# A change to a kernel

A Trainium2 kernel in Tile. Each change is traced through the code before it is run; then its result is given, and at the end why.

## The inputs

From the reference program:

~~~python
D_MODEL = 1024
BATCH = 1
SEQ = 512
DEPTH = 1
CHUNK = 64
PLE_DIM = 256
BRANCH_WIDTH = D_MODEL // 2
N_BRANCH = 4
SG_BLOCK = 128
SG_GROUPS = 4
SG_WIDTH = BRANCH_WIDTH
GLA_HEADS = 4
GLA_DK = 64
GLA_DV = BRANCH_WIDTH // GLA_HEADS
GLA_RANK = 16
GLA_TAU = 16.0
ATT_HEADS = 8
ATT_HD = BRANCH_WIDTH // ATT_HEADS
ATT_BAND = 9
MAX_REL = 256
REL_TABLE = CHUNK + MAX_REL
CONV_WIDTH = BRANCH_WIDTH
CONV_K = 31
D_FF = 4 * D_MODEL
EPS = 1e-6
NEG_INF = -1e30
IN_SPLITS = (SG_WIDTH, SG_WIDTH,
             GLA_HEADS * GLA_DK, GLA_HEADS * GLA_DK, GLA_HEADS * GLA_DV, GLA_HEADS * GLA_DV, GLA_RANK,
             ATT_HEADS * ATT_HD, ATT_HEADS * ATT_HD, ATT_HEADS * ATT_HD,
             CONV_WIDTH, CONV_WIDTH)
IN_COLS = 2 * SG_WIDTH + 2 * GLA_HEADS * GLA_DK + 2 * GLA_HEADS * GLA_DV + GLA_RANK + 3 * ATT_HEADS * ATT_HD + 2 * CONV_WIDTH
kernel_name = "hybrid_gated_branch_streaming_encoder"
_drawn_inputs = setup_inputs
def setup_inputs(seed: int = 0) -> dict:
    key = jax.random.key(seed)
    ks = iter(jax.random.split(key, 40))
    def nrm(shape, scale):
        return scale * jax.random.normal(next(ks), shape, jnp.float32)
    def gain(shape):
        return 1.0 + nrm(shape, 0.05)
    L = DEPTH
    return {
        "x": nrm((BATCH, SEQ, D_MODEL), 1.0),
        "p": nrm((DEPTH, BATCH, SEQ, PLE_DIM), 1.0),
        "norm1_g": gain((L, D_MODEL)),
        "w_in": nrm((L, D_MODEL, IN_COLS), D_MODEL ** -0.5),
        "sg_ln_g": gain((L, SG_WIDTH)),
        "sg_ln_b": nrm((L, SG_WIDTH), 0.02),
        "sg_w": nrm((L, SG_GROUPS, SG_BLOCK, SG_BLOCK), SG_BLOCK ** -0.5),
        "sg_b": 1.0 + nrm((L, SG_GROUPS, SG_BLOCK), 0.1),
        "gla_w_a2": nrm((L, GLA_RANK, GLA_HEADS * GLA_DK), GLA_RANK ** -0.5),
        "gla_b_a": nrm((L, GLA_HEADS * GLA_DK), 0.1),
        "gla_norm_g": gain((L, GLA_HEADS * GLA_DV)),
        "att_rel_bias": nrm((L, ATT_HEADS, REL_TABLE), 0.5),
        "conv_dw_w": nrm((L, CONV_K, CONV_WIDTH), CONV_K ** -0.5),
        "conv_dw_b": nrm((L, CONV_WIDTH), 0.02),
        "conv_ln_g": gain((L, CONV_WIDTH)),
        "conv_ln_b": nrm((L, CONV_WIDTH), 0.02),
        "w_branch": nrm((L, N_BRANCH, BRANCH_WIDTH, D_MODEL), BRANCH_WIDTH ** -0.5),
        "w_gate": nrm((L, N_BRANCH, D_MODEL, D_MODEL), D_MODEL ** -0.5),
        "b_gate": nrm((L, N_BRANCH, D_MODEL), 0.02),
        "w_out": nrm((L, D_MODEL, D_MODEL), D_MODEL ** -0.5),
        "norm2_g": gain((L, D_MODEL)),
        "w_ff1": nrm((L, D_MODEL, D_FF), D_MODEL ** -0.5),
        "w_ff2": nrm((L, D_FF, D_MODEL), D_FF ** -0.5),
        "norm3_g": gain((L, D_MODEL)),
        "w_ple_gate": nrm((L, D_MODEL, D_MODEL), D_MODEL ** -0.5),
        "b_ple_gate": nrm((L, D_MODEL), 0.02),
        "w_ple": nrm((L, PLE_DIM, D_MODEL), PLE_DIM ** -0.5),
        "final_g": gain((D_MODEL,)),
    }
def setup_inputs(seed=0):
    import zlib
    import numpy as np
    out = dict(_drawn_inputs(seed))
    spreads = {}
    factors = {'sg_ln_g': 4.318,
     'sg_ln_b': 21.851,
     'gla_b_a': 4.424,
     'gla_norm_g': 3.877,
     'conv_dw_b': 4.948,
     'conv_ln_g': 3.456,
     'conv_ln_b': 8.0,
     'b_gate': 8.0,
     'norm3_g': 36.272,
     'b_ple_gate': 200.0,
     'sg_b': 3.862,
     'att_rel_bias': 4.308}
    for name, (base, spread) in spreads.items():
        noise = np.random.default_rng([zlib.crc32(name.encode()), seed]).standard_normal(out[name].shape)
        drawn = base * np.exp(spread * noise) if base else spread * noise
        out[name] = __import__('jax').numpy.asarray(drawn.astype(out[name].dtype))
    for name, factor in factors.items():
        out[name] = (out[name] * factor).astype(out[name].dtype)
    return out
~~~

## The kernel

This version passes the check below. Parts that the changes do not touch are left out, as marked.

~~~python
from contextlib import ExitStack
import concourse.bass as bass
import concourse.tile as tile
from concourse import mybir
F32 = mybir.dt.float32
F32R = mybir.dt.float32r
I32 = mybir.dt.int32
AF = mybir.ActivationFunctionType
OP = mybir.AluOpType
PSUM = bass.MemoryType.PSUM
S = 512
D = 1024
BW = 512
EPS = 1e-6
NKD = D // 128
NKB = BW // 128
DFF = 4096
CONV_K = 31
SPLITS = (512, 512, 256, 256, 512, 512, 16, 512, 512, 512, 512, 512)
NAMES = ("sg_u", "sg_v", "g_q", "g_k", "g_v", "g_r", "g_a", "a_q", "a_k", "a_v", "c_a", "c_g")
COL = {}
_o = 0
for _n, _w in zip(NAMES, SPLITS):
    COL[_n] = _o
    _o += _w
VEC = {}
_o = 0
for _n, _w in (("n1", 8), ("n2", 8), ("n3", 8), ("dwb", 4), ("slg", 4), ("glag", 4), ("clg", 4), ("clb", 4),
               ("bg", 32), ("dww", 4 * CONV_K)):
    VEC[_n] = _o
    _o += _w
NVEC = _o
HALF0 = VEC["glag"]
W_SLOTS = 5
LEAD = 3
RAW = 4
FILL = 0.85
WARM = 4
E_SLOTS = 26
PAD = 16
SUMS = {"Q1": ("11",), "Q2": ("21",), "Q5": ("11", "12"), "Q6": ("11", "12", "22"), "Q7": ("12", "22"),
        "Q3": ("22",), "Q4": ("11", "12", "22", "21")}
ONTO = {"Q5": "Q1", "Q6": "Q5", "Q4": "Q6"}
ORDER = "Q1 F0 Q2 F1 Q5 F2 F3 Q6 F4 F5 Q7 F6 Q3 F7 Q4".split()
ORDER_LAST = "Q1 Q5 Q2 U0 Q6 Q3 Q7 U1 Q4".split()
MAKE = {"Q1": "s1", "Q2": "s2", "Q5": "s3", "F3": "s4", "Q6": "n22", "F5": "next a11", "Q4": "next a12"}
MAKE_LAST = {"Q1": "a12", "Q5": "s2", "Q2": "s4", "U0": "s3", "Q6": "n22"}
USES = {"Q1": "a11", "Q2": "a12", "Q5": "s1", "Q6": "s2", "Q7": "s3", "Q3": "s4", "Q4": "n22"}
GATES = ((1, 0), (1, 1), (0, 0), (0, 1), (3, 0), (3, 1))
GATE_SUMS = {"Q5": ("11", "12"), "Q1": ("11",), "Q6": ("11", "12", "22"), "Q2": ("21",), "Q7": ("12", "22"),
             "Q3": ("22",), "Q4": ("11", "12", "22", "21")}
GATE_ONTO = {"Q6": "Q5", "Q4": "Q6"}
GATE_ORDER = "Q5 Q1 B0 B1 Q6 Q2 Q3 Q7 B2 B3 Q4".split()
def gate_steps():
    out = []
    for i, e in enumerate(GATES + (None,)):
        for p in GATE_ORDER:
            if p in ("B0", "B1"):
                out.append((p, GATES[i - 1]) if i else ("S", 2 + int(p[1])))
            elif e is not None:
                out.append((p, e))
    return out
def layout():
    out = []
    loads = []
    at = {}
    def flush():
        for i in range(len(at.setdefault("done", [])), len(out)):
            at["done"].append(i)
            loads.append(((i,), out[i][-1], None))
    tok = lambda n: [("tok", "w_in", COL[n], 512, (2 * i, 2 * i + 1), 1024) for i in range(4)]
    ch = lambda n, m: ("ch", "w_in", COL[n] + 128 * m, 1024)
    out += tok("a_v")
    out += [("gka", i, 816 if i < 2 else 544) for i in range(3)]
    out += tok("g_v")
    for m in range(4):
        out += [ch("a_q", m), ch("a_k", m)]
    for m in range(4):
        out += [ch("c_g", m), ch("c_a", m)]
    out += [ch("g_q", m) for m in range(2)]
    out += [ch("g_r", m) for m in range(4)]
    def branch(n):
        for m in range(8):
            out.append(("gate", n, m, 1024))
            if m % 2 == 0:
                out.append(("br", n, m // 2, 1024))
    branch(2)
    out += tok("sg_v")
    out += [ch("sg_u", m) for m in range(2)]
    flush()
    last = {}
    blocks = {}
    for p, e in gate_steps():
        if p == "S":
            out.append(ch("sg_u", e))
            flush()
        elif p[0] == "B":
            if int(p[1]) % 2 == 0:
                out.append(("br", e[0], 2 * e[1] + int(p[1]) // 2, 1024))
                flush()
        else:
            if p == "Q5":
                for b in ("11", "12", "21", "22"):
                    blocks[b] = len(out)
                    out.append(("gblock", *e, int(b[0]) - 1, int(b[1]) - 1, 1024))
                    at["done"].append(blocks[b])
            old = GATE_ONTO.get(p)
            new = GATE_SUMS[p][len(GATE_SUMS[old]) if old else 0:]
            loads.append((tuple(blocks[b] for b in new), 1024, last[old] if old else None))
            last[p] = len(loads) - 1
    out += [("ch", "w_out", 128 * m, 1024) for m in range(8)]
    flush()
    ff1 = lambda g, m: ("ch", "w_ff1", 1024 * g + 128 * m, 1024)
    out += [ff1(0, m) for m in range(8)]
    flush()
    for g in range(4):
        blocks = {}
        for e in ("11", "12", "21", "22"):
            for h in range(2):
                blocks[e, h] = len(out)
                out.append(("ff2", g, int(e[0]) - 1, int(e[1]) - 1, h, 1024))
                at["done"].append(blocks[e, h])
        last = {}
        for e in ORDER if g < 3 else ORDER_LAST:
            if e[0] == "F":
                out.append(ff1(g + 1, int(e[1])))
                flush()
            elif e[0] == "U":
                out.append(("tok", "w_ple", 512 * int(e[1]), 512, (0, 1), 1024))
                flush()
            else:
                for h in range(2):
                    old = ONTO.get(e) if g < 3 or e != "Q5" else None
                    new = SUMS[e][len(SUMS[old]) if old else 0:]
                    loads.append((tuple(blocks[n, h] for n in new), 1024, last[old, h] if old else None))
                    last[e, h] = len(loads) - 1
    for half in range(2):
        out += [("tok", "w_ple_gate", 512 * half, 512, (2 * i, 2 * i + 1), 1024) for i in (2, 3, 0, 1)]
    flush()
    return out, loads
PIECES, LOADS = layout()
BY_DMA = {j for j, (srcs, n, onto) in enumerate(LOADS) if PIECES[srcs[0]][0] in ("gate", "br") and PIECES[srcs[0]][1] == 2
          or PIECES[srcs[0]][1:3] == ("w_in", COL["sg_v"])}
GROWN = {e[2] for e in LOADS if e[2] is not None}
def build(tc, x, w, vec, wa2, sgw, rows, rb, pt, out):
    nc = tc.nc
    PE, ACT, DVE, POOL = nc.tensor, nc.scalar, nc.vector, nc.gpsimd
    ctx = ExitStack()
    gpool = ctx.enter_context(tc.tile_pool(name="sb", bufs=1, reuse_waits="tile"))
    ppool = ctx.enter_context(tc.tile_pool(name="ps", bufs=1, space=PSUM))
    ctx.enter_context(tc.manual_schedule())
    early = ExitStack()
    epool = early.enter_context(tc.tile_pool(name="early", bufs=1, reuse_waits="tile"))
    attention = ExitStack()
    apool = attention.enter_context(tc.tile_pool(name="attention", bufs=1, reuse_waits="tile"))
    cnt = [0]
    cost = {"pe": 0.0, "dve": 0.0}
    def name(p):
        cnt[0] += 1
        return f"{p}{cnt[0]}"
    def U(dt=F32):
        return epool.tile([128, 512], dt, tag="u", bufs=E_SLOTS, name=name("u"))
    def X(dt=F32R):
        return gpool.tile([128, 512], dt, tag="x", bufs=16, name=name("x"))
    def H(dt=F32):
        return gpool.tile([128, 512], dt, tag="h", bufs=8, name=name("h"))
    def V():
        return gpool.tile([128, 512], F32, tag="v", bufs=3, name=name("v"))
    def bank():
        return ppool.tile([128, 512], F32, tag="bank", bufs=8, name=name("b"))
    def small(n):
        return gpool.tile([128, n], F32, tag=f"s{n}", bufs=8, name=name("s"))
    def size(ap):
        n = 1
        for d in ap.shape[1:]:
            n *= d
        return n
    def tt(o, a, b, op):
        cost["dve"] += 125 + 1.095 * size(o)
        return DVE.tensor_tensor(o, a, b, op=op)
    def stt(o, a, s, b, op0, op1):
        cost["dve"] += (125 if isinstance(s, float) else 190) + 1.095 * size(o)
        return DVE.scalar_tensor_tensor(o, a, s, b, op0=op0, op1=op1)
    def ts(o, a, s1, s2, op0, op1=None):
        cost["dve"] += 125 + 0.83 * size(o)
        if op1 is None:
            return DVE.tensor_scalar(o, a, s1, None, op0=op0)
        return DVE.tensor_scalar(o, a, s1, s2, op0=op0, op1=op1)
    def copy(o, a, **k):
        return ACT.activation(o, a, AF.Copy, **k)
    def mm(o, l, r, start, stop, **k):
        n = max(size(r), 256)
        cost["pe"] += n / 2.4 * (1 if r.dtype == F32R else 4) + 13
        PE.matmul(o, l, r, start=start, stop=stop, **k)
    def transpose(o, i):
        cost["pe"] += 110
        PE.transpose(o, i, ident)
    def split(src, slot=None):
        hi, lo = (slot or U)(F32R), (slot or U)(F32R)
        copy(hi, src)
        tt(lo, src, hi.bitcast(F32), OP.subtract)
        return hi, lo
    def splits(srcs):
        his, los = [X() for _ in srcs], [X() for _ in srcs]
        for hi, src in zip(his, srcs):
            copy(hi, src)
        for hi, lo, src in zip(his, los, srcs):
            tt(lo, src, hi.bitcast(F32), OP.subtract)
        return list(zip(his, los))
    def col(n, i):
        return vecs[:, VEC[n] + i:VEC[n] + i + 1]
    ident = gpool.tile([128, 128], F32, name="ident")
    later = gpool.tile([128, 128], F32, name="later")
    jp = gpool.tile([128, 128], I32, name="jp")
    mean = gpool.tile([128, 128], F32, name="mean")
    ind = gpool.tile([128, 2], F32, name="ind")
    ones = gpool.tile([128, 1], F32, name="ones")
    mhalf = gpool.tile([128, 16], F32, name="mhalf")
    vecs = gpool.tile([128, NVEC], F32, name="vecs")
    sq3 = gpool.tile([128, 2, 4], F32, name="sq3")
    gpool.tile([128, PAD], F32, name="pad")
    warm = U()
    raws, parts, grown = {}, {}, {}
    late = {}
    state = {"dma": 0, "split": 0}
    def load_piece():
        j = state["dma"]
        if j >= len(LOADS):
            return
        srcs, n, onto = LOADS[j]
        if onto is None:
            if j in GROWN:
                t = late["pool"].tile([128, 1024], F32, tag="grow", bufs=late["grow"], name=name("grow"))
            else:
                t = gpool.tile([128, 1024], F32, tag="raw", bufs=RAW, name=name("raw"))
            for a, b in ((0, 512), (512, n)) if j == 0 else ((0, n),):
                nc.sync.dma_start(t[:, a:b], w[srcs[0], :, a:b])
            srcs = srcs[1:]
        else:
# ... lines 240 to 246 left out
    def split_piece(between=None):
# ... lines 248 to 250 left out
        hi = gpool.tile([128, 1024], F32R, tag="wh", bufs=W_SLOTS, name=name("wh"))
        lo = gpool.tile([128, 1024], F32R, tag="wl", bufs=W_SLOTS, name=name("wl"))
# ... lines 253 to 261 left out
                tt(lo[:, a:b], t[:, a:b], hi[:, a:b].bitcast(F32), OP.subtract)
        parts[j] = (hi, lo)
        state["split"] += 1
        while state["dma"] < min(state["split"] + RAW, len(LOADS)) and (LOADS[state["dma"]][2] or 0) < state["split"]:
            load_piece()
    def prefetch(last, lead, most=2):
        k = 0
        while state["split"] < len(LOADS) and state["split"] <= last + lead:
            if state["split"] > last and k >= most:
                break
            split_piece()
            k += 1
    side = []
    filler = []
    def advance(point="start"):
        for e in list(side):
            if e[2] != point:
                continue
            if e[1] > 0:
                e[1] -= 1
                continue
            try:
                r = next(e[0])
                e[1:] = (0, r) if isinstance(r, str) else (r or 0, "start")
            except StopIteration:
                side.remove(e)
    def start(g, wait=0, first=False):
        side.insert(0 if first else len(side), [g, wait, "start"])
    def fill():
        while filler and cost["dve"] < FILL * cost["pe"]:
            try:
                next(filler[0])
            except StopIteration:
                filler.pop(0)
    now = [None]
    def middle():
        advance("mid")
        prefetch(*now[0])
    def step(last, mms, evac, own=True, lead=LEAD):
        prefetch(last, 0)
        now[0] = (last, lead)
        advance()
        b = bank() if own else None
        mms(b)
        fill()
        if evac is not None:
            evac(b)
        return b
    def tok_steps(key, pieces, xs, nw, after, counts=None, lead=LEAD):
        bs = [bank() for _ in range(4)]
        k0 = 0
        for i in range(pieces):
            n = counts[i] if counts else 2
            def mms(_, i=i, n=n, k0=k0):
                for k in range(n):
                    if k == n // 2:
                        middle()
                    for tb in range(4):
                        tok_mm(bs[tb][:, :nw], base[key] + i, k, tb, xs[k0 + k], nw, k0 + k == 0, k0 + k == NKD - 1)
            step(base[key] + i, mms, None, own=False, lead=lead)
            k0 += n
        for tb in range(4):
            after(tb, bs[tb])
    def ch_mm(b, j, xs, c0=0, width=128):
        hi, lo = parts[j]
        n = len(xs)
        sl = lambda t, k: t[:, k * width + c0:k * width + c0 + 128]
        seq = []
        for k in range(n - 1):
            seq += [(hi, k, 0), (hi, k, 1)]
        seq += [(lo, k, 0) for k in range(n - 1)]
        seq += [(hi, n - 1, 0), (hi, n - 1, 1), (lo, n - 1, 0)]
        for i, (t, k, q) in enumerate(seq):
            if i == len(seq) // 2:
                middle()
            mm(b, sl(t, k), xs[k][q], i == 0, i == len(seq) - 1)
    def tok_mm(o, j, i, tb, xk, nw, first, last, c0=0, cn=None):
        hi, lo = parts[j]
        c = slice(i * nw + c0, i * nw + c0 + (cn or nw))
        t = slice(tb * 128, tb * 128 + 128)
        mm(o, xk[0][:, t], hi[:, c], first, False)
        mm(o, xk[0][:, t], lo[:, c], False, False)
        mm(o, xk[1][:, t], hi[:, c], False, last)
    def power(ms, n):
        r = small(n)
        POOL.tensor_tensor(r, ms, mhalf[:, :n], op=OP.pow)
        return r
    def token_stats(b, ss, n=4, c0=0):
        for tb in range(4):
            mm(b[:, c0 + tb:c0 + tb + 1], ss[:, tb * 128:tb * 128 + 128], ones, True, True)
    def spread(r, c0=0):
        b = bank()
        for tb in range(4):
            transpose(b[:, tb * 128:tb * 128 + 128], r[:, c0 + tb:c0 + tb + 1].to_broadcast([128, 128]))
        return b
    def row(i):
        t = U()
        nc.sync.dma_start(t, bass.AP(tensor=rows.tensor, offset=rows.offset + i * 512, ap=[[0, 128], [1, 512]]))
        return t
    POOL.iota(jp, pattern=[[1, 128]], base=0, channel_multiplier=-1)
    DVE.memset(warm, 0.0)
    ACT.activation(ones, warm[:, 0:1], AF.Exp)
    DVE.memset(ones, 1.0)
    xs_raw = []
    def load_x():
        t = H()
        nc.sync.dma_start(t, x[len(xs_raw)])
        xs_raw.append(t)
    load_x()
    nc.sync.dma_start(vecs, vec)
    load_piece()
    load_x()
    load_x()
    load_piece()
    load_x()
    load_x()
    load_piece()
    load_x()
    load_x()
    load_x()
    load_piece()
    b = bank()
    for i in range(WARM):
        PE.matmul(b[:, 0:256], warm[:, 0:128], warm[:, 0:256], start=True, stop=True)
    DVE.tensor_scalar(ident, jp, 0.0, None, op0=OP.is_equal)
    DVE.memset(mhalf, -0.5)
    base = {}
    j = 0
    for key, n in (("a_v", 4), ("gka", 3), ("g_v", 4), ("qk", 8), ("conv", 8), ("g_q", 2), ("g_r", 4), ("br2", 12),
                   ("sg_v", 4), ("sg_u", 2)):
        base[key] = j
        j += n
    for p, e in gate_steps():
        if p not in ("B1", "B3"):
            base[p, e] = j
            j += 1
    for key, n in (("w_out", 8), ("ff", 8)):
        base[key] = j
        j += n
    for g in range(4):
        for e in ORDER if g < 3 else ORDER_LAST:
            base[e, g] = j
            j += 2 if e[0] == "Q" else 1
    for key in ("ple0", "ple1"):
        base[key] = j
        j += 4
    assert j == len(LOADS)
    ss = None
    xg = []
    vb = [bank() for _ in range(4)]
    xn = []
    st = {}
    for k in range(NKD):
        def scaled(k=k):
            hi, lo = U(F32R), U(F32R)
            copy(hi, xs_raw[k], scale=col("n1", k))
            stt(lo, xs_raw[k], col("n1", k), hi.bitcast(F32), OP.mult, OP.subtract)
            xg.append((hi, lo))
        if k == 0:
            scaled()
        if k % 2 == 0 or k > 4:
            split_piece(scaled if k > 4 else None)
        if k and k <= 4 or k > 4 and len(xg) == k:
            scaled()
        sq = U()
        ACT.activation(sq, xs_raw[k], AF.Square)
        if ss is None:
            ss = sq
        else:
            n_ = U()
            POOL.tensor_tensor(n_, ss, sq, op=OP.add)
            ss = n_
        if k == NKD - 1:
            b = bank()
            token_stats(b, ss)
            ms = small(4)
            ts(ms, b[:, 0:4], 1.0 / D, EPS, OP.mult, OP.add)
            r1 = power(ms, 4)
        for tb in range(4):
            tok_mm(vb[tb], k // 2, k % 2, tb, xg[k], 512, k == 0, k == NKD - 1)
        if k == NKD - 2:
            DVE.memset(ind, 0.0)
            DVE.memset(ind[0:64, 0:1], 1.0 / 16)
            DVE.memset(ind[64:128, 1:2], 1.0 / 16)
            DVE.memset(mean, 1.0 / BW)
            DVE.tensor_scalar(later, jp, 0.0, 1.0 / 16, op0=OP.is_lt, op1=OP.mult)
            DVE.memset(later[64:128, 0:64], 0.0)
            ts(vecs[:, HALF0:], vecs[:, HALF0:], 0.5, None, OP.mult)
    av = []
    for tb in range(4):
        av.append([])
        for i in range(2):
            t = U(F32R)
            v = t.rearrange("p (h q d) -> p h q d", h=4, q=2)
            src = vb[tb][:, i * 256:i * 256 + 256].rearrange("p (h d) -> p h d", h=4)
            copy(v[:, :, 0], src, scale=r1[:, tb:tb + 1])
            stt(v[:, :, 1], src, r1[:, tb:tb + 1], v[:, :, 0].bitcast(F32), OP.mult, OP.subtract)
            av[tb].append(t)
    def normalise():
        b = spread(r1)
        r1b = U()
        copy(r1b, b)
        yield
        for k in range(0, NKD, 2):
            ts_ = [U(), U()]
            for i in range(2):
                stt(ts_[i], xs_raw[k + i], col("n1", k + i), r1b, OP.mult, OP.mult)
            xn.extend(splits(ts_))
            yield
    wa2t = U()[0:33, 0:256]
    nc.sync.dma_start(wa2t, wa2)
    pads = []
    gk, gv, gq, gs, yb = [], [], [], [], [None] * 4
    alr = epool.tile([128, 64], F32, name="alr")
    def gla():
        b = bank()
        for tb in range(4):
            transpose(b[0:16, tb * 128:tb * 128 + 128], alr[:, tb * 16:tb * 16 + 16])
        at = U()
        POOL.memset(at[0:32], 0.0)
        copy(at[0:16], b[0:16])
        POOL.memset(at[32:33], 1.0)
        yield
        la = []
        for i in range(2):
            z = bank()
            for q in range(2):
                tb = 2 * i + q
                mm(z[:, q * 256:q * 256 + 256], at[0:33, tb * 128:tb * 128 + 128], wa2t, True, True)
            la.append(z)
        es = []
        for i in range(2):
            e = U()
            ACT.activation(e, la[i], AF.Abs)
            es.append(e)
        for e in es:
            ACT.activation(e, e, AF.Exp, scale=-1.0)
        for i in range(2):
            ACT.activation(es[i], es[i], AF.Ln, bias=1.0)
            stt(es[i], la[i], 0.0, es[i], OP.min, OP.subtract)
        la = es
        yield 1
        kd = []
        tot = bank()
        for i in range(2):
            b = bank()
            mm(b, later, la[i], True, True)
            e = U()
            ACT.activation(e, b, AF.Exp)
            tt(e, e, gk[i], OP.mult)
            kd.append(e)
        for tb in range(4):
            for pr in range(2):
                c = pr * 8 + tb * 2
                mm(tot[:, c:c + 2], la[tb // 2][:, (tb % 2) * 256 + pr * 128:(tb % 2) * 256 + pr * 128 + 128],
                   ind, True, True)
        dec = small(16)
        ACT.activation(dec, tot[:, 0:16], AF.Exp)
        yield 1
        while not pads:
            yield
        sts = []
        for c in range(8):
            tb, r0 = c // 2, 64 * (c % 2)
            b = bank()
            s = U()
            qq = [slice(pr * 256, pr * 256 + 256) for pr in range(2)]
            for pr, q in enumerate(qq):
                mm(b[:, q], kd[tb // 2][r0:r0 + 64, (tb % 2) * 256 + pr * 128:(tb % 2) * 256 + pr * 128 + 128],
                   gv[tb][r0:r0 + 64, q], True, True)
            for pr, q in enumerate(qq):
                if c:
                    stt(s[:, q], sts[-1][:, q], dec[:, pr * 8 + c:pr * 8 + c + 1], b[:, q], OP.mult, OP.add)
                else:
                    copy(s[:, q], b[:, q])
            sts.append(s)
            if c % 2:
                yield
        while len(gs) < 4:
            yield
        on = []
        for tb in range(4):
            o = [bank(), bank()]
            for c in (2 * tb, 2 * tb + 1):
                for h in range(4):
                    pr, r0 = h // 2, 64 * (h % 2)
                    mm(o[h % 2][64 * (c % 2):64 * (c % 2) + 64, pr * 128:pr * 128 + 128],
                       gq[pr][r0:r0 + 64, c * 64:c * 64 + 64],
                       sts[c][r0:r0 + 64, pr * 256 + (h % 2) * 128:pr * 256 + (h % 2) * 128 + 128], True, True)
            q, t = U(), U()
            ms = small(4)
            for i in range(2):
                ACT.activation(q[:, i * 256:i * 256 + 256], o[i][:, :256], AF.Square)
            cost["dve"] += 600
            DVE.tensor_reduce(ms, q.rearrange("p (h e) -> p h e", h=4), axis=mybir.AxisListType.X, op=OP.add)
            ts(ms, ms, 1.0 / 128, EPS, OP.mult, OP.add)
            r = power(ms, 4)
            for i in range(2):
                tt(t[:, i * 256:i * 256 + 256].rearrange("p (h e) -> p h e", h=2),
                   o[i][:, :256].rearrange("p (h e) -> p h e", h=2),
                   r[:, 2 * i:2 * i + 2, None].to_broadcast([128, 2, 128]), OP.mult)
            on.append(t)
            yield
        yield 1
        for h in range(4):
            b = bank()
            for tb in range(4):
                transpose(b[:, tb * 128:tb * 128 + 128], on[tb][:, ((h % 2) * 2 + h // 2) * 128:][:, :128])
            y = U()
            stt(y, b, col("glag", h), gs[h], OP.mult, OP.mult)
            yb[h] = split(y, H)
            if h % 2:
                yield
    start(normalise(), 0)
    def after(tb, b):
        if tb % 2 == 0:
            gk.append(H())
        copy(gk[-1][:, (tb % 2) * 256:(tb % 2) * 256 + 256], b[:, 0:256], scale=r1[:, tb:tb + 1])
        copy(alr[:, tb * 16:tb * 16 + 16], b[:, 256:272], scale=r1[:, tb:tb + 1])
    tok_steps("gka", 3, xg, 272, after, (3, 3, 2))
    start(gla(), 1, True)
    def after(tb, b):
        t = H()
        copy(t, b, scale=r1[:, tb:tb + 1])
        gv.append(t)
    tok_steps("g_v", 4, xg, 512, after)
    xg = xs_raw = None
    qs, ks_, ysum, yc = {}, {}, {}, [None] * 4
    order = (3, 2, 0, 1)
    at_q = {3: (0, 0), 2: (1, 0), 0: (1, 384), 1: (2, 0)}
    at_k = {0: (0, 0), 1: (1, 0), 3: (1, 384), 2: (2, 0)}
    def rel_load(h):
        m = V()
        nc.sync.dma_start(m, bass.AP(tensor=rb.tensor, offset=rb.offset + h * 639, ap=[[1, 128], [1, 512]]))
        rels[h] = m
    rels = {}
    for h in range(2):
        rel_load(h)
    def stacked(b, scale):
        t = apool.tile([128, 2, 512], F32R, tag="stack", bufs=6, name=name("stack"))
        for i in range(2):
            copy(t[0:64, i], b[64 * i:64 * i + 64], scale=scale)
        for i in range(2):
            stt(t[64:128, i], b[64 * i:64 * i + 64], scale, t[0:64, i].bitcast(F32), OP.mult, OP.subtract)
        return t
    def swapped(s):
        t = apool.tile([128, 2, 512], F32R, tag="stack", bufs=6, name=name("stack"))
        POOL.dma_start(t[0:64], s[64:128])
        POOL.dma_start(t[64:128], s[0:64])
        return t
    def head(h):
        hp, r0 = divmod(h, 2)
        r0 *= 64
        if h < 6:
            rel_load(h + 2)
        yield "mid"
        rel = rels.pop(h)
        POOL.memset(rel[0:64, 0:64], -1e30)
        q1, q2, k1 = (t[:, h % 2] for t in (*qs[hp], ks_[hp]))
        p = [U() for _ in range(3)]
        mx, nmx, sm, rc = small(4), small(4), small(4), small(4)
        sc = [bank() for _ in range(3)]
        def rows_of(t, b_):
            i, c = at_q[b_]
            return t[i][:, c:c + 128 * (b_ + 1)]
        for b_ in order:
            o = rows_of(sc, b_)
            n = 128 * (b_ + 1)
            tq = slice(b_ * 128, b_ * 128 + 128)
            mm(o, q1[:, tq], k1[:, 0:n], True, False)
            mm(o, q2[:, tq], k1[:, 0:n], False, True)
        for b_ in order:
            n = 128 * (b_ + 1)
            cost["dve"] += 80 + 1.05 * n
            DVE.tensor_tensor_reduce(out=rows_of(p, b_), in0=rows_of(sc, b_), in1=rel[:, 0:n][:, ::-1],
                                     scale=1.0, scalar=-3e38, op0=OP.add, op1=OP.max,
                                     accum_out=mx[:, b_:b_ + 1])
        ts(nmx, mx, -1.0, None, OP.mult)
        yield
        for b_ in order:
            pb = rows_of(p, b_)
            ACT.activation(pb, pb, AF.Exp, bias=nmx[:, b_:b_ + 1], accum_out=sm[:, b_:b_ + 1])
        yield "mid"
        DVE.reciprocal(rc, sm)
        for b_ in order:
            pb = rows_of(p, b_)
            ts(pb, pb, rc[:, b_:b_ + 1], None, OP.mult)
        yield
        tp = [bank() for _ in range(3)]
        for jb in (0, 1, 3, 2):
            i, c = at_k[jb]
            for b_ in range(jb, 4):
                transpose(tp[i][:, c + (b_ - jb) * 128:c + (b_ - jb) * 128 + 128],
                          rows_of(p, b_)[:, jb * 128:jb * 128 + 128])
        th, tl = [], []
        for i, n in ((0, 512), (1, 512), (2, 256)):
            hi, lo = U(F32R), U(F32R)
            copy(hi[:, :n], tp[i][:, :n])
            tt(lo[:, :n], tp[i][:, :n], hi[:, :n].bitcast(F32), OP.subtract)
            th.append(hi)
            tl.append(lo)
        yield
        o = bank()
        for jb in range(4):
            i, c = at_k[jb]
            n = 512 - 128 * jb
            v = av[jb][h // 4][:, (h % 4) * 128:(h % 4) * 128 + 128]
            dst = o[:, 128 * jb:512]
            mm(dst, v, th[i][:, c:c + n], jb == 0, False)
            mm(dst, v, tl[i][:, c:c + n], False, jb == 3)
# ... lines 672 to 681 left out
        def evac_q(b, hp=hp):
            t = stacked(b, 0.125)
            qs[hp] = (t, swapped(t))
        def evac_k(b, hp=hp):
            ks_[hp] = stacked(b, 1.0)
            start(head(2 * hp), 0)
            start(head(2 * hp + 1), 1)
# ... lines 689 to 691 left out
    def pair_split(pair, out):
        his, los = [U(F32R) for _ in pair], [U(F32R) for _ in pair]
        for hi, t in zip(his, pair):
            copy(hi, t)
        yield
        for hi, lo, t in zip(his, los, pair):
            tt(lo, t, hi.bitcast(F32), OP.subtract)
        out.extend(zip(his, los))
    acc = [None] * 4
    yd = []
    def taps():
        for t in range(CONV_K):
            for m in range(4):
                src = pads[m][:, t:t + 512]
                wc = vecs[:, VEC["dww"] + m * CONV_K + t:VEC["dww"] + m * CONV_K + t + 1]
                if t == 0:
                    acc[m] = U()
                    ts(acc[m], src, wc, col("dwb", m), OP.mult, OP.add)
                else:
                    stt(acc[m], src, wc, acc[m], OP.mult, OP.add)
                yield
        start(conv_norm(), 0)
# ... lines 714 to 758 left out
    for m in range(4):
        hold = {}
        def evac_g(b, hold=hold):
            t = U()
            ACT.activation(t, b, AF.Tanh, scale=0.5)
            hold["t"] = t
        def evac_a(b, hold=hold, m=m):
            t = epool.tile([128, 544], F32, name=f"pad{m}")
            DVE.memset(t[:, 0:CONV_K - 1], 0.0)
            stt(t[:, CONV_K - 1:CONV_K - 1 + 512], hold["t"], 1.0, b, OP.add, OP.mult)
            pads.append(t)
            if m == 3:
                filler.append(taps())
                cost["pe"] = cost["dve"] = 0.0
# ... lines 773 to 776 left out
        def evac(b):
            t = H()
            copy(t, b, scale=0.125)
            gq.append(t)
# ... lines 781 to 783 left out
        def evac(b):
            t = U()
            ACT.activation(t, b, AF.Tanh, scale=0.5)
            stt(t, t, 1.0, b, OP.add, OP.mult)
            gs.append(t)
# ... lines 789 to 791 left out
    def wait_for(ready):
        while side and not ready():
            advance()
            advance("mid")
    def merge(m, th, b, last=False):
        if merged[m] is None:
            merged[m] = U()
            stt(merged[m], th, 1.0, b, OP.add, OP.mult)
        else:
            stt(th, th, 1.0, b, OP.add, OP.mult)
            tt(merged[m], merged[m], th, OP.add)
        if last:
            hi, lo = U(F32R), U(F32R)
            copy(hi, merged[m], scale=0.5)
            stt(lo, merged[m], 0.5, hi.bitcast(F32), OP.mult, OP.subtract)
            merged[m] = (hi, lo)
    def gate_tanh(o, i, n, m):
        ACT.activation(o, i, AF.Tanh, scale=0.5, bias=col("bg", n * 8 + m))
    def branch(n, key, ys):
        j = base[key]
        for m in range(8):
            gj = j + (m // 2) * 3 + (0 if m % 2 == 0 else 2)
            bj = j + (m // 2) * 3 + 1
            gb = step(max(gj, bj), lambda b, gj=gj: ch_mm(b, gj, xn), None)
            def evac(b, m=m, gb=gb):
                th = U()
                gate_tanh(th, gb, n, m)
                merge(m, th, b)
            step(max(gj, bj), lambda b, bj=bj, m=m: ch_mm(b, bj, ys, c0=(m % 2) * 128, width=256), evac)
    wait_for(lambda: yc[3] is not None)
    attention.close()
    mpool = late["pool"] = early.enter_context(tc.tile_pool(name="gates", bufs=1, reuse_waits="tile"))
# ... lines 824 to 826 left out
    def quarter(i, k, q, f):
        return xn[4 * k + f][q][:, 256 * i:256 * i + 256]
    def combine():
        def parts_of(n, src):
            t = mpool.tile([128, 2, 4, 256], F32R, name=n)
            for h in range(2):
                copy(t[:, 0, 2 * h:2 * h + 2], src[h])
            yield "mid"
            for h in range(2):
                tt(t[:, 1, 2 * h:2 * h + 2], src[h], t[:, 0, 2 * h:2 * h + 2].bitcast(F32), OP.subtract)
            yield
            xsum[n] = [[t[:, q, f] for q in range(2)] for f in range(4)]
        va = [t.rearrange("p (k t) -> p k t", k=2) for t in x4]
        vt = mpool.tile([128, 2, 512], F32, tag="gb", bufs=1, name=name("vb"))
        vb = [vt[:, h].rearrange("p (k t) -> p k t", k=2) for h in range(2)]
        def add(v, f, i, k, op):
            o = v[f // 2][:, f % 2]
            for q in range(2):
                tt(o, o, quarter(i, k, q, f).bitcast(F32), op)
        def difference(v, f, a, b):
            o = v[f // 2][:, f % 2]
            tt(o, quarter(*a, 0, f).bitcast(F32), quarter(*b, 0, f).bitcast(F32), OP.subtract)
            tt(o, o, quarter(*a, 1, f).bitcast(F32), OP.add)
            tt(o, o, quarter(*b, 1, f).bitcast(F32), OP.subtract)
# ... lines 851 to 865 left out
    def last_sum():
        for f in range(4):
            copy(quarter(1, 0, 0, f), x4[f // 2][:, 256 * (f % 2):256 * (f % 2) + 256])
        yield "mid"
        for f in range(4):
            tt(quarter(1, 0, 1, f), x4[f // 2][:, 256 * (f % 2):256 * (f % 2) + 256],
               quarter(1, 0, 0, f).bitcast(F32), OP.subtract)
        xsum["s4"] = [[quarter(1, 0, q, f) for q in range(2)] for f in range(4)]
# ... lines 874 to 880 left out
    def sg_norm(tb, t):
        bs, ag, sh = small(6), small(2), small(1)
        DVE.bn_stats(bs, t)
        DVE.bn_aggr(ag, bs)
        ts(sh, ag[:, 1:2], EPS, None, OP.add)
        r = power(sh, 1)
        yield
        ts(t, t, ag[:, 0:1], r, OP.subtract, OP.mult)
    def sg_bias():
        yield 1
        b = bank()
        for g in range(4):
            mm(b[:, g * 128:g * 128 + 128], rowt[0][:, g * 128:g * 128 + 128], sgt[:, g, :], True, True)
        tt(rowt[1], rowt[1], b, OP.add)
# ... lines 895 to 909 left out
    def after(tb, b):
        t = U()
        ACT.activation(t, b, AF.Gelu_apprx_tanh)
        vn.append(t)
        start(sg_norm(tb, t), tb)
    start(sg_bias(), 0)
    tok_steps("sg_v", 4, xn, 512, after)
    def sg_u(m, j):
        def evac(b):
            t = U()
            ACT.activation(t, b, AF.Gelu_apprx_tanh)
            su.append(t)
            if m == 3:
                start(sg_mix(), 0)
                start(last_sum(), 0, True)
        step(j, lambda b: ch_mm(b, j, xn), evac)
# ... lines 926 to 930 left out
    def load_residual():
        for m in range(8):
            t = H()
            nc.sync.dma_start(t, x[m])
            xr.append(t)
            yield
# ... lines 937 to 941 left out
    def gate_product(p, e):
# ... lines 943 to 959 left out
        def evac(_):
            b = gb[bk]
            b2 = b.rearrange("p (m t) -> p m t", m=2)
            if p == "Q1":
                ga[e] = mpool.tile([128, 2, 512], F32, tag="ga", bufs=2, name=name("ga"))
                copy(ga[e][:, :, 0:256], b2)
            elif p == "Q5":
                gc[e] = mpool.tile([128, 2, 512], F32, tag="gb", bufs=1, name=name("gb"))
# ... lines 968 to 987 left out
    def branch_product(m, e):
        n, u = e
        j = base[f"B{m // 2 * 2}", e]
        if m == 2 and u == 0:
            wait_for(done[n])
        th = (ga, gc)[m // 2][e][:, m % 2]
        step(j, lambda b: ch_mm(b, j, ys_of[n], c0=(m % 2) * 128, width=256),
             lambda b: merge(4 * u + m, th, b, last=n == 3))
# ... lines 996 to 1006 left out
    def add_square(t):
        q = U() if ssq["s"] is not None else V()
        ACT.activation(q, t, AF.Square)
        if ssq["s"] is None:
            ssq["s"] = q
        else:
            tt(ssq["s"], ssq["s"], q, OP.add)
    def scaled_split(t, g):
        hi, lo = X(), X()
        copy(hi, t, scale=g)
        stt(lo, t, g, hi.bitcast(F32), OP.mult, OP.subtract)
        return hi, lo
    for m in range(8):
        def evac(b, m=m):
            h = xr[m]
            tt(h, h, b, OP.add)
            hg.append(scaled_split(h, col("n2", m)))
            hs.append(h)
            add_square(h)
# ... lines 1026 to 1033 left out
    lpool = late["pool"] = ctx.enter_context(tc.tile_pool(name="late", bufs=1, reuse_waits="tile"))
    rn = {}
    def norm_stats():
        b = bank()
        token_stats(b, ssq["s"])
        ms = small(4)
        ts(ms, b[:, 0:4], 1.0 / D, EPS, OP.mult, OP.add)
        r = power(ms, 4)
        ssq["s"] = None
        yield
        b = spread(r)
        t = V()
        copy(t, b)
        rn["n2"] = t
    start(norm_stats(), 1)
    held = []
    act = {}
    def ff_evac(b, g, m):
        held.append((b, g, m))
        if "n2" in rn:
            while held:
                ff_one(*held.pop(0))
    def ff_one(b, g, m):
        if m % 4 == 0:
            act[g, m // 4] = lpool.tile([128, 4, 512], F32, tag="act", bufs=3, name=name("act"))
        a = act[g, m // 4][:, m % 4]
        stt(a, b, 0.0, rn["n2"], OP.max, OP.mult)
        ACT.activation(a, a, AF.Square)
    ht = {}
    def to_tokens():
        for half in range(2):
            for tb in range(4):
                b = bank()
                for k in range(4):
                    transpose(b[:, k * 128:k * 128 + 128], hs[half * 4 + k][:, tb * 128:tb * 128 + 128])
                t = ht[tb, half] = lpool.tile([128, 512], F32, tag="ht", bufs=8, name=name("ht"))
                copy(t, b)
                yield
        hs.clear()
    combos = {}
    def block(g, i, k):
        return act[g, k][:, :, 256 * i:256 * i + 256]
    def make(g, n):
# ... lines 1077 to 1083 left out
        else:
            if n in ("s1", "s3"):
                combos[n] = lpool.tile([128, 4, 256], F32, tag=n, bufs=1, name=name(n))
# ... lines 1087 to 1095 left out
        t = lpool.tile([128, 2, 4, 256], F32R, tag="combo", bufs=4, name=name("combo"))
# ... lines 1097 to 1107 left out
    CHAIN = {"Q1": 1, "Q2": 1, "Q5": 3, "Q3": 3, "Q6": 2, "Q7": 2, "Q4": 2}
    first_q = {}
    def add_to(tb, half, b, op=OP.add):
        tt(ht[tb, half], ht[tb, half], b, op)
    def spread_q1(i, t):
        add_to(i, 1, t, OP.subtract)
        add_to(2 + i, 1, t, OP.subtract)
        add_to(2 + i, 0, t)
# ... lines 1116 to 1176 left out
    def embedding(half):
        j = base[f"U{half}", 3]
        t = lpool.tile([128, 4, 512], F32, tag="act", bufs=3, name=name("act"))
        bs = [bank() for _ in range(4)]
        def mms(_):
            for tb in range(4):
                if tb == 2:
                    middle()
                for k in range(2):
                    tok_mm(bs[tb], j, k, tb, ptt[k], 512, k == 0, k == 1)
                copy(t[:, tb], bs[tb])
                ups[tb, half] = t[:, tb]
        step(j, mms, None, own=False)
    hg3 = [None] * 8
    def to_channels(k):
        b = bank()
        for tb in range(4):
            transpose(b[:, tb * 128:tb * 128 + 128], ht[tb, k // 4][:, (k % 4) * 128:(k % 4) * 128 + 128])
        hg3[k] = scaled_split(b, col("n3", k))
    def squares(half):
        for tb in range(4):
            q = V()
            ACT.activation(q, ht[tb, half], AF.Square, accum_out=sq3[:, half, tb:tb + 1])
# ... lines 1200 to 1231 left out
    def gate_stats():
        ms = small(4)
        tt(ms, sq3[:, 0], sq3[:, 1], OP.add)
        ts(ms, ms, 1.0 / D, EPS, OP.mult, OP.add)
        rn["n3"] = power(ms, 4)
# ... lines 1237 to 1239 left out
    zt = [lpool.tile([128, 4, 512], F32, tag="combo", bufs=4, name=name("z")) for _ in range(2)]
    def gate(tb, half, b, c=slice(0, 512)):
        z = zs[tb, half] = zt[half][:, tb, c]
        stt(z, b[:, c], rn["n3"][:, tb:tb + 1], rowp[half][:, c], OP.mult, OP.add)
        ACT.activation(z, z, AF.Tanh, scale=0.5)
    def embed(tb, half, c=slice(0, 512)):
        z = zs.pop((tb, half))
        stt(z, z, 1.0, ups[tb, half][:, c], OP.add, OP.mult)
        h = ht[tb, half][:, c]
        stt(h, z, 0.5, h, OP.mult, OP.add)
        a = small(1)
        ACT.activation(z, h, AF.Square, accum_out=a)
        return a
    rms = {}
    def add_sum(tb, a, last=False):
        e = small(1)
        ts(e, a, 1.0 / D, sums.get(tb, EPS), OP.mult, OP.add)
        sums[tb] = e
        if last:
            rms[tb] = power(e, 1)
    def send(tb, half, c):
        nc.sync.dma_start(out[0, tb * 128:tb * 128 + 128, half * 512 + c.start:half * 512 + c.stop], ht[tb, half][:, c])
    def gained(tb, half, c=slice(0, 512)):
        tt(ht[tb, half][:, c], ht[tb, half][:, c], rowp[2 + half][:, c], OP.mult)
    def finish(tb, half, c=slice(0, 512), gain=True):
        o = ht[tb, half][:, c]
        if gain:
            stt(o, o, rms[tb], rowp[2 + half][:, c], OP.mult, OP.mult)
        else:
            copy(o, o, scale=rms[tb])
        send(tb, half, c)
    late_k = (4, 5, 6, 7, 0, 1, 2, 3)
    def channels():
        for i in range(0, 4, 2):
            to_channels(i)
            to_channels(i + 1)
            yield
# ... lines 1277 to 1279 left out
        def mms(_, i=i):
            for q in range(2):
                if q:
                    middle()
                for tb in range(4):
                    tok_mm(bs[tb], base["ple0"] + i, q, tb, hg3[late_k[2 * i + q]], 512, i + q == 0, i + q == 4 and q == 1)
# ... lines 1286 to 1289 left out
    def second(tb, b, c0=0, cn=512):
        for k in range(NKD):
            if cn == 512 and k == NKD // 2:
                middle()
            tok_mm(b[:, c0:c0 + cn], base["ple1"] + k // 2, k % 2, tb, hg3[late_k[k]], 512, k == 0, k == NKD - 1, c0, cn)
# ... lines 1295 to 1330 left out
def kernel(**inputs):
# ... lines 1332 to 1338 left out
    def parts_first(m):
        return m.reshape(-1, 128, m.shape[1]).transpose(1, 0, 2)
# ... lines 1341 to 1384 left out
    args = [nc.dram_tensor(k, v.shape, F32, kind="ExternalInput").ap() for k, v in arrays.items()]
    args.append(nc.dram_tensor("out", (1, S, D), F32, kind="ExternalOutput").ap())
# ... lines 1387 to 1391 left out
~~~

## The check

Each version is built for the chip and then run in the instruction-level simulator with its race detector on. The run must end, and the outputs must be finite and agree with the reference within bounds. A version can fail by a data race, a semaphore race, a deadlock, NaN or inf, wrong values, a read of memory that it has not written, or a refusal by the build. The simulator fills memory that was never written with NaN and refuses most reads of bytes that still belong to an earlier tile. Tile gives a tile its slot at its first write; tiles of one tag take their slots in the order in which the code first writes them, while other ready work may be reordered; a deadlock over slots is found when the kernel is built.

## Change 1, to the kernel above

~~~diff
--- before.py
+++ after.py
@@ -36,7 +36,7 @@
 RAW = 4
 FILL = 0.85
 WARM = 4
-E_SLOTS = 26
+E_SLOTS = 24
 PAD = 16
 SUMS = {"Q1": ("11",), "Q2": ("21",), "Q5": ("11", "12"), "Q6": ("11", "12", "22"), "Q7": ("12", "22"),
         "Q3": ("22",), "Q4": ("11", "12", "22", "21")}
~~~

### Trace

1. The diff has one hunk: `E_SLOTS = 26` becomes `E_SLOTS = 24`. The only printed use is `tag="u", bufs=E_SLOTS` in `U()`. Tag "u" in pool "early" loses two slots of [128, 512] 4-byte elements, 2 KiB each per partition. No shape, index or bank changes. Partly omitted bodies (`split_piece`, `load_piece`) show no "u" use in the printed lines.

2. Space: 26 × 2048 = 53,248 bytes per partition becomes 24 × 2048 = 49,152. The pool shrinks, so a refusal for space is not a risk of this hunk.

3. The first loop's live "u" tiles: `hi, lo = U(F32R), U(F32R)` runs eight times, and `xg` keeps 16 tiles. `warm` dies after its readers. The squares add `sq`, `ss` and `n_`, at most three at once, so the peak is about 19 near k = 7. Does the loop already exceed 24? It does not. Even with `warm` it stays below.

4. Next, `av`: `for tb in range(4)`, `for i in range(2)`, `t = U(F32R)` gives eight tiles. The attention heads read them much later (`v = av[jb][h // 4]...`), so they stay. The squares are gone after `token_stats`. Live: 16 + 8 = 24, exactly full. `xg` cannot go yet: `tok_steps("gka", 3, xg, ...)` and then `tok_steps("g_v", 4, xg, ...)` both read it. The earliest release is that of `xg[0]`, after the fourth token block of g_v step 0.

5. The next first write of tag "u" is `wa2t = U()[0:33, 0:256]` with its DMA, tile 25. After it comes `r1b = U()`, `copy(r1b, b)` in `normalise`, tile 26. With 26 slots both fit at once. With 24 neither fits, and both wait for `xg` tiles that only g_v step 0 releases.

6. Does merely waiting suffice, as it must for tiles 27 and 28 (`ts_ = [U(), U()]`) in the passing version? Those also need `xg` releases. The weight splits, with their own tags, can still feed g_v there. The question is whether g_v step 0 can complete while `r1b` is unwritten.

7. PSUM banks, tag "bank", 8 slots. `vb` and the statistics bank are released by `av` and `ts(ms, ...)`. In the advance of gka step 0, `spread(r1)` writes one bank, whose reader is `copy(r1b, b)`. Then `bs = [bank() for _ in range(4)]` of gka is written: 5 banks. g_v needs four more: 9. So g_v's fourth bank needs either the spread bank or a gka bank to be released.

8. The spread bank: its release needs `copy(r1b, b)`, which needs a "u" slot, hence g_v step 0. No exit there.

9. A gka bank: `after` does `gk.append(H())` and copies `b[:, 0:256]` into it at tb = 0 and again at tb = 2. Tag "h" has 8 slots, all held by the eight `xs_raw` tiles. Their last readers are in `normalise`: `stt(ts_[i], xs_raw[k + i], col("n1", k + i), r1b, ...)`. That read needs `r1b` and also "u" slots for `ts_`. So the first `gk` tile waits on `r1b`, and the second follows in tag order. All four gka banks stay held, since tb = 1 and tb = 3 write into the same two tiles.

10. Could g_v free an `xg` tile with only three banks? `tok_mm` runs `for tb in range(4)` inside each k, and `bs[3]` is read against `xg[0]` too. Without the fourth bank the readers of `xg[0]` are unfinished, so neither hi nor lo is released. `xg[1]` comes later still.

11. The cycle: `wa2t` and `r1b` wait for `xg[0]`; `xg[0]` waits for g_v on its fourth bank; that bank waits for the spread bank (read by `r1b`) or a gka bank; the gka bank waits for `gk`, which waits for `xs_raw`, read only with `r1b`. At 26, `r1b` takes the last slot, the spread bank is freed, 4 + 4 banks fit, and step 0 of g_v releases four "u" tiles for `ts_`. This agrees with the passing value.

12. Weighing: no operand or uninitialised read changes, and slot reuse remains guarded by releases, so no race or stale value is met first. The cycle rests on printed lines and on fixed first-write order within a tag, and independent reordering does not break it. The forecast is a slot deadlock, found when the kernel is built.

Verdict before the run: it deadlocks (chance of passing: 4 in 100).

### Result

The version deadlocked.

~~~text
DeadlockException: Deadlock detected!
Tile u79_357 (needed by I-358, InstDMACopy from kernel.py::472) is waiting for a slot of tag 'u' of pool 'early' (bufs=24); all of that tag's slots are held by u19_121, u20_122, u25_147, u26_148, u32_173, u33_174, u36_193, u37_194, u43_219, u44_220, u49_241, u50_242, u56_267, u57_268, u63_300, u64_301, u71_333, u72_336, u73_339, u74_342, u75_345, u76_348, u77_351, u78_354.
If the tiles on a line above must be live at the same time, raise bufs= for their tag or give some of them another tag.
  line 1387, in kernel: with tile.TileContext(nc) as tc:
~~~

## Trying a fix

Steps 4, 5 and 11 found this fault: `u79_357` is `wa2t`, and the 24 holders are sixteen `xg` and eight `av` tiles. Both `wa2t` and the following `r1b` need storage outside tag "u"; tag "v" is still idle.

~~~diff
--- before.py
+++ after.py
@@ -460,5 +460,5 @@
     def normalise():
         b = spread(r1)
-        r1b = U()
+        r1b = V()
         copy(r1b, b)
         yield
@@ -469,5 +469,5 @@
             xn.extend(splits(ts_))
             yield
-    wa2t = U()[0:33, 0:256]
+    wa2t = epool.tile([128, 256], F32, name="wa2t")[0:33]
     nc.sync.dma_start(wa2t, wa2)
     pads = []
~~~

`r1b` is written without a "u" slot, so the spread bank is freed and g_v gets its fourth bank. It shares three "v" slots with two early `rel_load` tiles and dies in `normalise`. `wa2t` adds 1,024 bytes; 49,152 + 1,024 stays below the former 53,248. The main risk is later: attention heads, `sts` and convolution tiles now have 24 slots where 26 passed, and partly omitted bodies hide their exact peak. Chance of passing: 66 in 100.

The patched version deadlocked.

~~~text
DeadlockException: Deadlock detected!
Tile raw771_4139 (needed by I-4140, InstDMACopy from kernel.py::237) is waiting for a slot of tag 'raw' of pool 'sb' (bufs=4); all of that tag's slots are held by raw741_3939, raw745_3971, raw758_4054, raw765_4091.
Tile u751_4002 (needed by I-4005, InstTensorTensor from kernel.py::180) is waiting for a slot of tag 'u' of pool 'early' (bufs=24); all of that tag's slots are held by u443_1970, u444_1972, u445_1974, u446_1976, u497_2297, u516_2403, u526_2471, u549_2569, u559_2637, u566_2697, u576_2764, u583_2826, u660_3317, u661_3318, u662_3319, u663_3320, u671_3375, u672_3376, u673_3377, u674_3378, u747_3994, u748_3996, u749_3998, u750_4000.
If the tiles on a line above must be live at the same time, raise bufs= for their tag or give some of them another tag.
  line 1387, in kernel: with tile.TileContext(nc) as tc:
~~~

### A second try, on top of the first

The first fault is gone; a later shortage that it hid now shows. On the "u" line, `u751_4002` is wanted by a tensor_tensor at I-4005. The ids suggest the 24 holders: likely `acc` in 443 to 446, eight `merged` tiles from 497 to 583, eight split tiles of the sg branch in 660 to 663 and 671 to 674, and four `conv_norm` temporaries, 747 to 750. That is 4 + 8 + 8 + 4 = 24. The "raw" line is likely a follower: splits queue behind the blocked work. The change took the two slots this phase used. Two tiles living through it can move until the last merge. Moving two of `acc` would free them too early for `yd`; `merged[6]` and `merged[7]` outlast it. `wa2t` is dead by then, so one tile serves it and `merged[6]`; tag "v" takes the other.

~~~diff
--- before.py
+++ after.py
@@ -469,5 +469,7 @@
             xn.extend(splits(ts_))
             yield
-    wa2t = epool.tile([128, 256], F32, name="wa2t")[0:33]
+    def spare():
+        return epool.tile([128, 512], F32, tag="spare", bufs=1, name=name("spare"))
+    wa2t = spare()[0:33, 0:256]
     nc.sync.dma_start(wa2t, wa2)
     pads = []
@@ -796,5 +798,5 @@
     def merge(m, th, b, last=False):
         if merged[m] is None:
-            merged[m] = U()
+            merged[m] = spare() if m == 6 else V() if m == 7 else U()
             stt(merged[m], th, 1.0, b, OP.add, OP.mult)
         else:
~~~

From branch 2 until the final merges, tag "u" carries two tiles fewer, which restores the room that 26 slots gave there. Space is 49,152 + 2,048 = 51,200 bytes, below 53,248. `merged[7]` dies before `add_square` asks for its "v" tile. The risk is the left-out part of `conv_norm`: it may need all three "v" slots, of which two remain, or more temporaries than estimated. Chance of passing: 77 in 100.

The patched version passed the check.

The run confirms slots and space for both moves together; neither was tested alone, and the patched version was not run on a chip. The patch cures the shortage, keeping `E_SLOTS = 24` but giving back 2,048 of the 4,096 bytes saved. "From branch 2 until the final merges" is too early: `merged[6]` and `merged[7]` are first written at its end. The reading of the `acc`, sg and `conv_norm` tiles guessed at left-out lines.

## Why change 1 failed

First writes of one tag take slots in code order. A tile therefore waits for a release among the tiles before it, and a release that lies behind the waiting tile closes a ring through "bank" and "h". Before the change, the 26 slots held both `wa2t` and `r1b`, so the ring never formed. The message names no bank or "h" tile; those links come from the code.

Moving both tiles out of tag "u" opened this ring, but it was not enough for 24 slots. The first try says that both tiles need other storage, which is not shown: the ring runs through `r1b`, and once `r1b` has another tag the printed code lets `wa2t` wait for a slot that g_v step 0 releases. That smaller move was not run. A slot count must cover every phase of the kernel. The second phase holds the eight `merged` tiles through the gate products of branches 1 and 0, beside tiles of other branches and short-lived temporaries, and the former count had room for the sum. The message names no variable: that eight of the holders are `merged` is read from the ids and the code order, and the passing run agrees. The identity of the other tiles is likely only, since the lines of `conv_norm` and `sg_mix` are left out. Giving `merged[6]` and `merged[7]` other storage lowers the demand for as long as those two live, and the passing run agrees with that count.

On a chip. The build stops while the instructions are being ordered, so no program exists and nothing reaches a chip.

The trace in hindsight. The cause reached is the right one for the first fault. Steps 4 and 5 decided it: 16 + 8 = 24 tiles hold the tag, and `wa2t` is tile 25. Both steps hold. One phrase of step 10 is wrong: the matmuls of `tok_mm` write `bs[3]` and read `xg[0]`; they do not read the bank, and the conclusion of the step stands. Step 6 rests partly on the omitted lines of `split_piece`. The first result settles which tile waits first, but does not show the bank links of steps 7 to 10. The trace stopped at the first deadlock and did not count the later phases; the first try showed that they too lacked slots, and the patched version supplies them.

To carry over. When a tag's slot count is cut, count the live tiles at each tight point, not only the first, then ask whether the next tile in code order must be written before any holder can be released, following the wait through the other tags (here "bank" and "h").
